# A change to a kernel

A Trainium2 kernel in raw Bass. Each change is traced through the code before it is run; then its result is given, and at the end why.

## The inputs

From the reference program:

~~~python
D_MODEL = 1024
BATCH = 1
SEQ = 512
DEPTH = 2
CHUNK = 64
N_A_LAYERS = DEPTH // 2
N_B_LAYERS = DEPTH - N_A_LAYERS
RWKV_HEAD = 64
RWKV_HEADS = D_MODEL // RWKV_HEAD
DECAY_LORA = 64
A_LORA = 64
GATE_LORA = 160
LNX_EPS = 64e-5
DA_HEAD_DIM = 64
DA_HEADS = D_MODEL // (2 * DA_HEAD_DIM)
DA_V_DIM = 2 * DA_HEAD_DIM
ROPE_DIM = DA_HEAD_DIM // 4
ROPE_THETA = 500000.0
Q_BLOCK = 128
SUBLN_EPS = 1e-5
D_FF = ((8 * D_MODEL + 3 * 256 - 1) // (3 * 256)) * 256
NORM_EPS = 1e-6
MIX_WIDTH = D_MODEL
BRANCH = MIX_WIDTH // 2
GLA_HEADS = 4
GLA_DK = BRANCH // 2 // GLA_HEADS
GLA_DV = BRANCH // GLA_HEADS
GLA_RANK = 16
GLA_TAU = 16.0
GLA_CHUNK = 64
SGU_GROUPS = 4
SGU_CHUNK = 128
SGU_CH = BRANCH // SGU_GROUPS
RET_HEADS = 4
RET_DK = BRANCH // 2 // RET_HEADS
RET_DV = BRANCH // RET_HEADS
RET_CHUNK = 128
ROPE_BASE = 10000.0
POOL_WINDOWS = (2, 4, 8, 16)
POOL_CH = BRANCH // len(POOL_WINDOWS)
DN_ALPHA = (2 * DEPTH) ** 0.25
DN_BETA = (8 * DEPTH) ** -0.25
LN_EPS = 1e-5
def setup_inputs(seed=0):
    out = dict(first_inputs(seed))
    for name, value in second_inputs(seed + 1).items():
        if name != "x":
            out[name + "_2"] = value
    return out
def setup_inputs(seed=0):
    import zlib
    import numpy as np
    out = dict(_drawn_inputs(seed))
    spreads = {}
    factors = {'rw_w1': 3.249,
     'rw_w2': 3.244,
     'rw_lnx_w': 3.751,
     'kv_g': 3.315,
     'k_norm_g': 5.156,
     'da_q_norm_g': 4.976,
     'da_lam_q2': 3.169,
     'da_subln_g': 5.336,
     'l0_b_a_2': 8.0,
     'l0_gla_norm_g_2': 3.67,
     'l0_sgu_ln_g_2': 8.0,
     'l0_sgu_ln_b_2': 31.238,
     'l0_b_s_2': 3.28,
     'l1_ret_norm_g_2': 3.806,
     'l1_pool_scale_2': 8.0,
     'l1_ln_b_2': 2.806}
    for name, (base, spread) in spreads.items():
        noise = np.random.default_rng([zlib.crc32(name.encode()), seed]).standard_normal(out[name].shape)
        drawn = base * np.exp(spread * noise) if base else spread * noise
        out[name] = __import__('jax').numpy.asarray(drawn.astype(out[name].dtype))
    for name, factor in factors.items():
        out[name] = (out[name] * factor).astype(out[name].dtype)
    return out
~~~

## The kernel

This version passes the check below. Parts that the changes do not touch are left out, as marked.

~~~python
from contextlib import ExitStack
import numpy as np
import concourse.bass as bass
from concourse import mybir
F32 = mybir.dt.float32
F32R = mybir.dt.float32r
BF16 = mybir.dt.bfloat16
I32 = mybir.dt.int32
ALU = mybir.AluOpType
ACT = mybir.ActivationFunctionType
AX = mybir.AxisListType
P = 128
S = 512
D = 1024
KT = D // P
TT = S // P
F = 2816
FT = F // P
HEADS, HN = 16, 64
# ... lines 20 to 23 left out
EXPW = float(np.exp(-0.5))
# ... lines 25 to 36 left out
NCST = C_ORDER + 16
# ... lines 38 to 148 left out
def make_plan():
# ... lines 150 to 171 left out
    for n, c in (("oq", 1), ("ok", 1), ("ov", 2), ("op", 2), ("ogd", 2), ("ogc", 2)):
# ... lines 173 to 207 left out
        self.before = {}
        self.user = {}
    def add(self, key, banks, eng):
        banks = (banks,) if isinstance(banks, int) else tuple(banks)
        self.n[eng] += 1
        self.info[key] = (banks, eng, len(self.order), self.n[eng])
        self.before[key] = [self.user[b] for b in banks if b in self.user]
        for b in banks:
            self.user[b] = ("job", key)
        self.order.append(key)
# ... lines 218 to 275 left out
ODD_BESIDE = ("op", "ogd", "ogc")
ODD_AT = {0: (("rt", 0),), 1: (("rt", 1),), 3: (("rt", 2),), 4: (("rt", 3),), 8: (("ks", 0),),
# ... lines 278 to 302 left out
TAIL = ([("X", NCH - 2)] + units_of_out(0, 1) + [("U", NCH - 2), ("center", 2)] + units_of_out(1, 3)
        + [("W", 1), ("SY", NCH - 2), ("spread", 2), ("scale", 2), ("bv", 3), ("YS", NCH - 2), ("yt", 2, 0)]
        + units_of_out(3, 5) + [("X", NCH - 1), ("yt", 2, 1)] + units_of_out(5, 6) + [("U", NCH - 1)]
        + units_of_out(6, 8) + [("Oe", 0), ("W", 2), ("SY", NCH - 1), ("YS", NCH - 1), ("vb", 3)])
END = (units_of_out(8, 16) + [("center", 3), ("spread", 3), ("yh", 2), ("W", 3), ("scale", 3), ("Oe", 1)]
       + units_of_out(16, 18) + [("yt", 3), ("yh", 3)] + units_of_out(18, 24))
def core_slots(tt):
# ... lines 310 to 324 left out
    for name in ("start", "X0", "N0", "center", "U0", "T0", "SY0", "N1", "spread", "YS0", "scale", "T1", "bv", "bt", "yt",
                 "N2", "X1", "T2", "U1", "N3", "SY1", "T3", "YS1", "vb", "N4", "Ak", "T4", "Rb", "T5", "bonT", "AV", "Rk",
                 "kt"):
        if not tt and name in BONUS_AFTER:
# ... lines 329 to 335 left out
        elif name in ("center", "spread", "scale", "yt") and tt >= 2:
# ... lines 337 to 345 left out
        if not tt and name in gates:
            out += [("G", gates[name])]
    return out
def make_jobs():
# ... lines 350 to 366 left out
    for tt in range(TT + 2):
# ... lines 368 to 475 left out
    j.step("oq")
    j.step("ok")
    for k in range(KT):
        j.add(("xT", 1, k), 4 + k % 2, "D")
    for n in ("ov", "op", "ogd", "ogc"):
        j.step(n)
    for n in range(48):
        for what, i in ODD_AT.get(n, ()):
# ... lines 484 to 486 left out
            elif what == "rt":
# ... lines 488 to 492 left out
            elif what in ("rmean", "rrb"):
                j.add((what, i), 6 + i % 2, "D")
            elif what == "sq" and i == 3:
                j.add(("rvar",), 4, "A")
# ... lines 497 to 502 stand in the diff
    return sum(NDMA.get(PL.slots[q][0], 2) for q in range(n % 2, n + 1, 2))
def regions(n, t):
    name = PL.slots[n][0]
    v = t[:, :].rearrange("p (k c) -> p k c", k=8)
# ... lines 507 to 519 left out
def build(nc, t, out):
    JB = make_jobs()
    ctx = ExitStack()
    with ctx:
# ... lines 524 to 538 left out
        def sem(name):
            return ctx.enter_context(nc.semaphore(name))
        x = sb("x", [P, KT, S])
        xf = sb("xf", [P, 2, S])
        rt = sb("rt", [P, S])
        cst = sb("cst", [P, NCST])
# ... lines 545 to 550 left out
        yshift, ymean, rstd = sb("yshift", [P, TT]), sb("ymean", [P, TT]), sb("rstd", [P, TT])
        ybias, ypart = sb("ybias", [P, TT]), sb("ypart", [P, TT])
# ... lines 553 to 571 left out
        a_ = here(arena + size([P, KT, S + 1], F32))
        prow = [a_("prow0", [P, P]), a_("prow1", [NROWS_B, P])]
        heads_f = a_("heads_f", [P, D])
        a_ = here(arena)
# ... lines 576 to 600 left out
        mixk = [rt, here(midf_at + size([P, len(CORE_MASKS), CH], F32))("mixk", [P, S])]
# ... lines 602 to 630 left out
        a_ = here(arena)
# ... lines 632 to 634 left out
        a_ = here(arena)
# ... lines 636 to 649 left out
        a_ = here(arena)
# ... lines 651 to 675 left out
        a_ = here(arena)
        omix = a_("omix", [P, KT, S])
        oqk = a_("oqk", [P, 4, S])
        ov = a_("ov", [P, TT, S])
        ogc = a_("ogc", [P, 4, S])
        ogd = a_("ogd", [P, 4, S])
# ... lines 682 to 688 left out
        pool16 = a_("pool16", [P, 16])
        wpl = a_("wpl", [P, 4, P])
        on_hi = a_("on_hi", [P, S], F32R)
        on_lo = a_("on_lo", [P, S], F32R)
        assert a_.spot[0] <= (end - 5 * size([P, S], F32)) // 32 * 32, (a_.spot[0] - end) / 2048
# ... lines 694 to 699 stand in the diff
        x_in = [sem(f"x_in{i}") for i in range(4)]
        heads_in = sem("heads_in")
        keep_in = sem("keep_in")
        lvl_in = sem("lvl_in")
        raw_full = [sem("raw_full0"), sem("raw_full1")]
# ... lines 705 to 708 left out
        job_done = sem("job_done")
# ... lines 710 to 752 left out
        pad_p = sem("pad_p")
        sv_ready = sem("sv_ready")
        gate_p = sem("gate_p")
        mix_a = sem("mix_a")
# ... lines 757 to 762 stand in the diff
        rot_done = sem("rot_done")
        r_state = sem("r_state")
        win_p, win_d = sem("win_p"), sem("win_d")
        omix_a = sem("omix_a")
        def bank(i, n=S):
            return psum[:, i, 0:n]
        def job_banks(key):
            return tuple(b % 8 for b in JB.info[key][0])
        def wait_done(eng, key):
            eng.wait_ge(job_done, JB.info[key][2] + 1)
# ... lines 773 to 788 left out
        def pcol(name, i=0, rows=slice(0, P)):
            return pv[rows, PV[name] + i:PV[name] + i + 1]
        def c_(name, n=P, o=0):
            return cst[:, CST[name] + o:CST[name] + o + n]
# ... lines 793 to 835 left out
        def token_rows(tt, k0=0, k1=KT):
            return x[:, k0:k1, P * tt:P * tt + P]
# ... lines 838 to 846 left out
        def _(sp):
            def weight_src(n):
# ... lines 849 to 852 left out
                inner = {"eq": ("l0_w_in_2", 0), "ek": ("l0_w_in_2", 256), "ev": ("l0_w_in_2", 512),
                         "ega": ("l0_w_in_2", 1024), "eu": ("l0_w_in_2", 1552), "esv": ("l0_w_in_2", 2064),
                         "egb": ("l0_w_in_2", 2576), "oq": ("l1_w_in_2", 0), "ok": ("l1_w_in_2", 256),
                         "ov": ("l1_w_in_2", 512), "ogc": ("l1_w_in_2", 1024), "op": ("l1_w_in_2", 1536),
                         "ogd": ("l1_w_in_2", 2048)}
# ... lines 858 to 875 left out
            def fill(n):
                if n >= 2:
                    sp.wait_ge(lo_ready, n - 1)
                for dst, src in weight_src(n):
                    sp.dma_start(dst, src).then_inc(raw_full[n % 2], 16)
# ... lines 881 to 883 left out
            def fill_ffn(layer):
                n0 = PL.first_slot[f"gu{layer}"]
                src = t["ffn_w_gu"][layer].rearrange("(k p) (g c) -> p k g c", p=P, g=2)
                with sp.Fori(0, FT // 2) as i:
                    for j in range(2):
                        sp.wait_ge(lo_ready, n0 + j - 1 + 2 * i)
                        d3 = wv(weight_raw[(n0 + j) % 2])
                        for g in range(2):
                            sp.dma_start(d3[:, :, P * g:P * g + P],
# ... lines 893 to 896 left out
                with sp.Fori(0, 2) as i:
                    for j in range(6):
                        sp.wait_ge(lo_ready, n0 + j - 1 + 6 * i)
                        ks = 8 if j % 3 < 2 else 6
                        for k0, k1 in ((0, 4), (4, ks)):
                            sp.dma_start(wv(weight_raw[(n0 + j) % 2])[:, k0:k1, :],
# ... lines 903 to 905 left out
            def fill_rows(i, rows):
                r = 0
                for name, n in rows:
                    src = t[name]
                    if name in ("k_norm_g", "da_q_norm_g"):
                        src = src if len(src.shape) == 1 else src[0]
                        for half in range(2):
                            sp.dma_start(prow[i][r:r + 1, 64 * half:64 * half + 64],
                                         src.rearrange("(a b) -> a b", a=1)).then_inc(rows_in[i], 16)
                    else:
                        dims = " ".join("abc"[:len(src.shape)])
                        flat = src.rearrange(f"{dims} -> ({dims})") if len(src.shape) > 1 else src
                        sp.dma_start(prow[i][r:r + n, :], flat.rearrange("(r c) -> r c", c=P)).then_inc(rows_in[i], 16)
                    r += n
            sp.dma_start(c_("ident"), t["c_main"][:, CST["ident"]:CST["ident"] + P]).then_inc(ident_in, 16)
            for i in range(4):
                sp.dma_start(xtok[:, :, 256 * i:256 * i + 256],
# ... lines 923 to 926 left out
            for i, name in enumerate(("da_lam_q1", "da_lam_k1", "da_lam_q2", "da_lam_k2")):
                sp.dma_start(lamr[0:1, 64 * i:64 * i + 64], t[name]).then_inc(lam_in, 16)
            fill(1)
            for i, name in enumerate(("rw_w1", "rw_a1")):
                sp.dma_start(first_raw[:, :, 64 * i:64 * i + 64], t[name][0].rearrange("(k p) c -> p k c", p=P)
                             ).then_inc(lora_in[0], 16)
            sp.dma_start(cst[:, P:NCST], t["c_main"][:, P:NCST]).then_inc(cst_in, 16)
            fill_rows(1, ROWS_B)
            sp.dma_start(heads_f[:, :], t["c_heads"]).then_inc(heads_in, 16)
            sp.dma_start(keep[:, :], t["c_keep"]).then_inc(keep_in, 16)
            wait_done(sp, ("xh", KT - 1))
            for i, name in enumerate(("rw_w2", "rw_a2")):
                sp.dma_start(second_raw[halves(i), :], t[name][0]).then_inc(lora_in[1], 16)
# ... lines 940 to 943 left out
            sp.wait_ge(mid_l, 2)
            sp.dma_start(lvl[:, :, :], t["c_levels"].rearrange("p (n c) -> p n c", c=CH)).then_inc(lvl_in, 16)
            fill_product("g2")
            wait_job(sp, ("T", TT - 1, 0, 1))
            fill(OUT_SLOT)
            wait_job(sp, ("AV", TT - 1))
# ... lines 950 to 953 left out
            wait_product(sp, "dn0")
            sp.dma_start(rope[:, :, :], t["c_rope"].rearrange("p (a s) -> p a s", a=2)).then_inc(rope_in, 16)
# ... lines 956 to 960 left out
            wait_product(sp, "dn1")
            sp.dma_start(keep_e[:, :], t["c_keep"]).then_inc(small_in, 16)
            sp.dma_start(wa2[:, :], t["l0_w_a2_2"]).then_inc(small_in, 16)
            sp.dma_start(ws[:, :, :], t["l0_w_s_2"].rearrange("g t s -> t g s")).then_inc(small_in, 16)
            sp.dma_start(bsr[0:1, :], t["l0_b_s_2"].rearrange("(a g) t -> a (g t)", a=1)).then_inc(small_in, 16)
            for name in ("elr", "ev", "esv", "eu", "egb", "ega", "eo"):
                fill_product(name)
            fill_product("oq")
            fill_product("ok")
            wait_product(sp, "eo")
            sp.dma_start(posi[:, :], t["positions_2"].to_broadcast([P, S])).then_inc(pos_in, 16)
            sp.dma_start(cret[:, :], t["c_ret"]).then_inc(odd_in, 16)
            sp.dma_start(wpl[:, :, :], t["l1_w_pool_2"].rearrange("g c d -> c g d")).then_inc(odd_in, 16)
            for name in ("ov", "op", "ogd", "ogc", "oo"):
                fill_product(name)
            wait_job(sp, ("rrb", 3))
            for i, name in enumerate(("l1_ln_g_2", "l1_ln_b_2")):
                src = t[name]
                dims = " ".join("abc"[:len(src.shape)])
# ... lines 980 to 986 stand in the diff
        @block.gpsimd
        def _(pool):
            seq = [0]
            def link(ins):
                seq[0] += 1
                ins.then_inc(pool_seq, 1)
                pool.wait_ge(pool_seq, seq[0])
# ... lines 994 to 1004 left out
            def low_product(name):
                for i in range(sum(1 for q in PL.slots if q[0] == name)):
                    low(PL.first_slot[name] + i)
# ... lines 1008 to 1026 left out
            for name in ("r", "g1", "v", "g2"):
                low_product(name)
# ... lines 1029 to 1053 left out
            for name in ("q", "kk", "kv", "ao"):
                low_product(name)
            low_ffn(1)
            low(PL.first_slot["eq"], cut=False)
            for name in ("ek", "elr", "ev", "esv", "eu", "egb", "ega"):
                low_product(name)
            wait_product(pool, "egb")
# ... lines 1061 to 1069 stand in the diff
            link(pool.memset(psh[:, :, 0:PAD], 0.0))
            wait_product(pool, "op")
            for g in range(4):
                if g >= 1:
                    pool.wait_ge(win_d, g)
# ... lines 1075 to 1079 left out
                                             src[:, PAD - sh:PAD - sh + S], ALU.add)
                    if i < g:
                        link(ins)
                    src = dst
                ins.then_inc(win_p, 1)
# ... lines 1085 to 1090 stand in the diff
            def link(ins):
                seq[0] += 1
                ins.then_inc(act_seq, 1)
                act.wait_ge(act_seq, seq[0])
            def ffn(layer):
# ... lines 1096 to 1139 left out
            def mix_first(v, mu, k):
                i = 8 * v + k
                if v == 0:
                    if k % 2 == 0:
                        empty(("xh", k), h_sb[:, k, 1:S + 1], scale=pcol("g_mix", k))
# ... lines 1145 to 1149 left out
                act.activation(mixed_at(k), h_sb[:, k, 1:S + 1], ACT.Copy,
                               scale=omu[:, 8 * mu + k:8 * mu + k + 1]).then_inc(mix_half, 1)
# ... lines 1152 to 1160 left out
            def norm_squares(i, v=None, early=None):
# ... lines 1162 to 1172 left out
                act.activation(rt[:, :], bank(6), ACT.Sqrt, bias=cst[:, C_EPS6:C_EPS6 + 1],
                               scale=1.0 / D).then_inc(job_a, 1)
# ... lines 1175 to 1193 left out
            def layer_norm(n):
# ... lines 1195 to 1199 left out
                for p in range(2):
                    k0, k1 = ((0, 6), (6, 8))[p]
                    for tt in range(TT):
                        if p == 0 and tt:
                            act.wait_ge(ln_sq, 2 * TT * n + tt)
                        elif p:
                            act.wait_ge(ln_sq, 2 * TT * n + TT)
                            act.wait_ge(ln_x, TT * n + tt + 1)
# ... lines 1208 to 1215 stand in the diff
                        act.activation(token_rows(tt), token_rows(tt), ACT.Identity, bias=ybias[:, tt:tt + 1],
                                       scale=rstd[:, tt:tt + 1]).then_inc(ln_za, 1)
                    for k in range(KT):
                        empty(("xF", k), x[:, k, :], ACT.Identity, bias=pcol("l0_ln_b_2", k),
                              scale=pcol("l0_ln_g_2", k))
                        wait_job(act, ("xF", k))
                        x_high1(XV["odd"], k, x)
                        if k == 5:
                            next_slot(PL.first["oq"])
            def odd_angles():
                act.wait_ge(ang_d, 1)
                act.activation(csn[:, 1, :], orw[:, 0, :], ACT.Sin)
                act.activation(csn[:, 0, :], orw[:, 0, :], ACT.Sin, scale=0.5).then_inc(ang_a, 1)
            act.wait_ge(ident_in, 16)
            act.activation(ybias[:, :], cst[:, 0:TT], ACT.Sqrt)
# ... lines 1231 to 1233 left out
            act.activation(ypart[:, :], ypart[:, :], ACT.Sqrt).then_inc(tok_root, 1)
# ... lines 1235 to 1243 left out
            def ring_first(j):
# ... lines 1245 to 1249 left out
                act.activation(mixed_at(j), h_sb[:, j % KT, 1:S + 1], ACT.Copy,
                               scale=omu[:, mu:mu + 1]).then_inc(ring_half, 1)
# ... lines 1252 to 1258 left out
            def low_rank(n, func):
                rows, key = halves(n), ("first", n)
                wait_done(act, key)
                act.activation(midf[rows, :], psum[rows, job_banks(key)[0], :], func).then_inc(job_a, 1)
                wait_job(act, key)
                act.activation(mid_hi[rows, :], midf[rows, :], ACT.Copy).then_inc(mid_h, 1)
            def sigmoids(slot):
                for m in SECOND_AT.get(slot, ()):
                    key, k = ("second", m), m % KT
                    wait_done(act, key)
                    act.activation((u0, af)[m // KT][:, k, :], bank(job_banks(key)[0]), ACT.Sigmoid,
                                   bias=pcol(("rw_w0", "rw_a0")[m // KT], k)).then_inc(job_a, 1)
# ... lines 1271 to 1276 left out
            def key_tile(k):
                act.activation(sgf[:, k % 2, :], kf[:, k, :], ACT.Square, scale=pcol("rw_k_k", k)).then_inc(sq_k, 1)
                act.wait_ge(w_sum, k + 1)
                act.activation(u0[:, k, :].rearrange("p (n c) -> p n c", c=CH)[:, :, 1:CH],
                               rf[:, k, :].rearrange("p (n c) -> p n c", c=CH)[:, :, 0:CH - 1], ACT.Exp,
                               scale=-EXPW).then_inc(w_exp, 1)
                if k >= 2:
                    act.wait_ge(key_d, 5 * (k - 2) + 5)
                act.activation(mixk[k % 2][:, :], af[:, k, :], ACT.Identity, bias=oka[:, k:k + 1],
                               scale=pcol("rw_k_a", k)).then_inc(k_gain, 1)
                act.activation(pchunk[:, k, :], rf[:, k, CH - 1:S:CH], ACT.Exp, scale=-EXPW)
                act.activation(grow[k % 2][:, :], rf[:, k, :], ACT.Exp, scale=EXPW).then_inc(k_grow, 1)
                act.wait_ge(k_grow, k + 1)
                act.activation(rf[:, k, :], rf[:, k, :], ACT.Exp, scale=-EXPW).then_inc(r_decay, 1)
# ... lines 1291 to 1312 left out
            for j in range(9, 16):
                ring_high(j)
                if j == 10:
                    low_rank(0, ACT.Tanh)
                    act.activation(ybias[:, :], cst[:, 0:TT], ACT.Sigmoid)
# ... lines 1318 to 1332 left out
            act.activation(sgf[:, 0, :], bank(4), ACT.Sqrt).then_inc(job_a, 1)
# ... lines 1334 to 1358 left out
            for h in range(2):
                at_ = CST["ident"] + CH * h
                ins = act.activation(TN0[halves(h), :, :, 0, :, :].rearrange("p g b k c -> p (g b) k c"),
                                     cst[halves(h), None, None, at_:at_ + CH].to_broadcast([CH, 4, 4, CH]), ACT.Copy)
            ins.then_inc(eye_ready, 1)
            for tt in range(TT + 2):
                for what, n, *lv in core_slots(tt):
                    if what == "B" and n == KT:
                        wait_done(act, ("bonus",))
                        act.activation(rt[0:16, :], psum[0:16, 5, :], ACT.Copy).then_inc(job_a, 1)
# ... lines 1369 to 1418 left out
                    elif what == "vb":
# ... lines 1420 to 1422 left out
                        for k in range(KT):
                            last = act.activation(rf[:, k, P * n:P * n + P],
                                                  psum[:, b + k // 4, P * (k % 4):P * (k % 4) + P], ACT.Identity,
                                                  bias=pcol("rw_lnx_b", k))
# ... lines 1427 to 1431 left out
                    elif what == "spread":
                        act.wait_ge(y_var, n + 1)
                        act.activation(per_head(1), per_head(1), ACT.Sqrt, bias=cst[:, C_EPSL:C_EPSL + 1],
                                       scale=1.0 / HN).then_inc(y_root, 1)
                    elif what == "W":
                        high(OUT_SLOT + n)
                    elif what == "yh":
                        for half in range(2 if n == TT - 1 else 1):
                            k = slice(4 * half, 4 * half + 4) if n == TT - 1 else slice(0, KT)
                            act.wait_ge(z_ready, n + half + 1)
# ... lines 1442 to 1452 left out
            def qk_part(n):
                for what, w, i in QK_AT.get(n, ()):
# ... lines 1455 to 1459 left out
                    elif what == "root":
# ... lines 1461 to 1466 left out
                        act.activation(rq if w == "q" else rk, bank(job_banks(key)[0]), ACT.Sqrt,
                                       bias=cst[:, C_EPS6:C_EPS6 + 1], scale=1.0 / HN).then_inc(job_a, 1)
# ... lines 1469 to 1480 left out
            def values_out(i, m):
                for r in range(2):
                    tt = 2 * m + r
                    ins = act.activation(av[:, tt, 256 * i:256 * i + 256],
                                         psum[:, step_banks(PL.first["kv"] + i)[m], 256 * r:256 * r + 256],
                                         ACT.Copy, scale=col[:, 24 + tt:25 + tt])
# ... lines 1487 to 1490 left out
            for p in range(N_UNITS + 2):
# ... lines 1492 to 1500 left out
                if p < N_UNITS:
# ... lines 1502 to 1504 left out
                    for sub in range(2):
                        q = 2 * (p % 3) + sub
                        ins = act.activation(Pb[:, q, 0:P * (tq + 1)], psum[:, b[sub], 0:P * (tq + 1)], ACT.Exp,
                                             bias=col[:, 4 + q:5 + q],
                                             scale=invq[:, tq, 2 * hd + sub:2 * hd + sub + 1],
# ... lines 1510 to 1523 left out
                if p == N_UNITS:
                    act.activation(ybias[:, :], cst[:, 0:TT], ACT.Sqrt)
            wait_done(act, ("osq",))
            act.activation(rt[:, :], bank(job_banks(("osq",))[0]), ACT.Sqrt, scale=1.0 / P
                           ).then_inc(job_a, 1)
            act.wait_ge(kn_f, 6)
            act.activation(n_hi[:, :], rt[:, :], ACT.Copy).then_inc(kn_h, 1)
# ... lines 1531 to 1550 left out
            for m in range(2):
                wait_done(act, ("za", m))
                ins = act.activation(gw[:, m, :], bank(job_banks(("za", m))[0]), ACT.Abs, bias=pcol("l0_b_a_2", m))
            link(ins)
            link(act.activation(gw[:, 0:2, :], gw[:, 0:2, :], ACT.Exp, scale=-1.0))
            act.activation(gw[:, 0:2, :], gw[:, 0:2, :], ACT.Ln, bias=cst[:, CST["ones"]:CST["ones"] + 1]
# ... lines 1557 to 1559 left out
            act.activation(gend[:, :, :], gcum[:, :, CH - 1:S:CH], ACT.Exp, scale=1.0 / 16)
            act.activation(gw[:, 0:2, :], gcum[:, :, :], ACT.Exp, scale=1.0 / 16)
            act.activation(gw[:, 2:4, :], gcum[:, :, :], ACT.Exp, scale=-1.0 / 16).then_inc(gl_a, 1)
            plain_last("esv", esv, func=ACT.Gelu_apprx_tanh)
            def even_part(n):
                for what, i in EVEN_AT.get(n, ()):
# ... lines 1566 to 1586 left out
                    elif what == "root":
                        for key, dst in (("gosq", rt[:, :]), ("svar", elr[:, :])):
                            wait_done(act, (key,))
                            act.activation(dst, bank(job_banks((key,))[0]), ACT.Sqrt,
                                           bias=cst[:, C_EPS5:C_EPS5 + 1], scale=1.0 / P).then_inc(job_a, 1)
                    elif what == "inv":
# ... lines 1593 to 1595 left out
                        act.activation(en_hi[:, :], (rt[:, :], elr[:, :])[i], ACT.Copy).then_inc(kn_h, 1)
# ... lines 1597 to 1613 left out
            plain_last("oq", oqk, ahead=False)
            plain_last("ok", oqk[:, 2:4, :])
            plain_last("ov", ov, tokens=True)
            def odd_part(n):
                for what, i in ODD_AT.get(n, ()):
# ... lines 1619 to 1628 left out
                    elif what == "inv":
                        wait_done(act, ("rvar",))
                        act.activation(rt[:, :], bank(job_banks(("rvar",))[0]), ACT.Sqrt,
                                       bias=cst[:, C_EPS5:C_EPS5 + 1], scale=1.0 / P).then_inc(job_a, 1)
                        act.wait_ge(kn_f, 9)
                        act.activation(on_hi[:, :], rt[:, :], ACT.Copy).then_inc(kn_h, 1)
# ... lines 1635 to 1637 left out
            for p_, (name, dst, func) in enumerate((("op", opp[:, :, PAD:PAD + S], ACT.Copy),
                                                    ("ogd", ogd, ACT.Silu), ("ogc", ogc, ACT.Silu))):
# ... lines 1640 to 1645 left out
        def _(dve):
            seq = [0]
            def link(ins):
                seq[0] += 1
                ins.then_inc(dve_seq, 1)
                dve.wait_ge(dve_seq, seq[0])
# ... lines 1652 to 1666 left out
            def norm_scale(i):
                wait_job(dve, ("rms", i))
                dve.reciprocal(rt[:, :], rt[:, :]).then_inc(rt_ready, 1)
# ... lines 1670 to 1684 left out
            def out_add(s):
                cols, t0 = OUT_AT[s]
                dve.wait_ge(kstep, step_end(s))
                for m in range(2):
                    rows = x[:, 2 * cols + m, t0:t0 + 256]
                    last = dve.tensor_tensor(rows, rows, psum[:, step_banks(s)[m], 0:256], ALU.add)
# ... lines 1691 to 1704 left out
            def ffn(layer):
                s0 = PL.first[f"gu{layer}"]
                with dve.Fori(0, FT // 2) as i:
                    for j in range(2):
                        b = step_banks(s0 + j)
                        dve.wait_ge(kstep, step_end(s0 + j) + 16 * i)
                        dve.tensor_tensor(sgate[:, j, :], rt[:, :], bank(b[0]), ALU.mult).then_inc(ff_raw, 1)
                        dve.tensor_tensor(xf[:, j, :], rt[:, :], bank(b[1]), ALU.mult).then_inc(step_d, 1)
# ... lines 1713 to 1720 left out
            def new_state(old, new, key):
                b = bank(job_banks(key)[0]).rearrange("p (h c) -> p h c", h=4)
                for half in range(2):
                    own = c_("blk")[:, 64 * half:64 * half + 1]
                    if old is not None:
                        ins = dve.scalar_tensor_tensor(out=new[:, half:4:2, :], in0=b[:, half:4:2, :], scalar=own,
                                                       in1=old[:, half:4:2, :], op0=ALU.mult, op1=ALU.add)
                    else:
                        ins = dve.tensor_scalar(new[:, half:4:2, :], b[:, half:4:2, :], own, None, ALU.mult)
# ... lines 1730 to 1735 left out
            def layer_norm(n):
                name = ("eo", "oo")[n]
                wait_job(dve, ("xT", n, KT - 1))
                for i in range(4):
# ... lines 1740 to 1742 left out
                    for tt in range(TT):
# ... lines 1744 to 1747 left out
                        rows = token_rows(tt, 2 * i, 2 * i + 2)
                        ins = dve.scalar_tensor_tensor(
                            out=rows, in0=rows, scalar=ALPHA,
# ... lines 1751 to 1764 left out
                link(dve.tensor_reduce(ymean[:, :], ysum[:, :, :], AX.X, ALU.add))
                link(dve.tensor_scalar(ymean[:, :], ymean[:, :], -1.0 / D, None, ALU.mult))
                dve.wait_ge(ln_shift, n + 1)
                link(dve.tensor_tensor(ybias[:, :], ymean[:, :], yshift[:, :], ALU.subtract))
                link(dve.tensor_tensor(ybias[:, :], ybias[:, :], ybias[:, :], ALU.mult))
                dve.wait_ge(ln_sq, 2 * TT * (n + 1))
                link(dve.tensor_reduce(ypart[:, :], ysq[:, :, :], AX.X, ALU.add))
                dve.scalar_tensor_tensor(out=ypart[:, :], in0=ypart[:, :], scalar=1.0 / D, in1=ybias[:, :], op0=ALU.mult,
                                         op1=ALU.subtract).then_inc(ln_var, 1)
                def product_with_gain(tt, half):
                    rows = token_rows(tt, 4 * half, 4 * half + 4)
                    dve.scalar_tensor_tensor(out=rows, in0=rows, scalar=ymean[:, tt:tt + 1],
                                             in1=bank(job_banks(("gb", half))[0]).rearrange("p (k c) -> p k c", c=P),
                                             op0=ALU.add, op1=ALU.mult).then_inc(ln_t, 1)
                if n:
                    for half in range(2):
                        wait_done(dve, ("gb", half))
# ... lines 1782 to 1796 stand in the diff
                    for half in range(2):
                        dve.wait_ge(ln_t, 2 * tt + half + 1)
                        if tt == 0:
                            wait_done(dve, ("gb", 2 + half))
                        dve.scalar_tensor_tensor(
                            out=ost[:, tt, S * half:S * half + S].rearrange("p (k c) -> p k c", c=P),
                            in0=token_rows(tt, 4 * half, 4 * half + 4), scalar=rstd[:, tt:tt + 1],
                            in1=bank(job_banks(("gb", 2 + half))[0]).rearrange("p (k c) -> p k c", c=P),
                            op0=ALU.mult, op1=ALU.add).then_inc(ln_out, 1)
            def head_inverse(key, count, hi, lo):
                wait_job(dve, key)
                dve.reciprocal(rt[:, :], rt[:, :]).then_inc(kn_f, 1)
                dve.wait_ge(kn_h, count)
                dve.tensor_tensor(lo[:, :], rt[:, :], hi[:, :].bitcast(F32), ALU.subtract).then_inc(kn_l, 1)
# ... lines 1811 to 1822 left out
            dve.reciprocal(rstd[:, :], ypart[:, :]).then_inc(tok_inv, 1)
            dve.wait_ge(tok_inv, 1)
            for tt in range(TT):
                ins = dve.tensor_scalar(dg[:, tt, :], c_("ident"), rstd[:, tt:tt + 1], None, ALU.mult)
# ... lines 1827 to 1848 left out
            def mid_low(n, rows):
                dve.wait_ge(mid_h, n)
                dve.tensor_tensor(mid_lo[rows, :], midf[rows, :], mid_hi[rows, :].bitcast(F32),
# ... lines 1852 to 1943 left out
            for tt in range(TT + 2):
                for what, n, *lv in core_slots(tt):
# ... lines 1946 to 2023 left out
                    elif what == "scale":
# ... lines 2025 to 2029 left out
                    elif what == "yt":
# ... lines 2031 to 2042 left out
                        def gated(k):
                            rows = tile_of(rf, n)[:, k, :]
                            dve.tensor_tensor(rows, rows, tile_of(gate, n)[:, k, :], ALU.mult).then_inc(z_ready, 1)
# ... lines 2046 to 2062 left out
                    elif what == "yh" and n == TT - 1:
                        for half in range(2):
                            k = slice(4 * half, 4 * half + 4)
                            dve.wait_ge(yh_ready, n + half + 1)
# ... lines 2067 to 2082 left out
            def scaled(name, dst, steps):
                for i in steps:
                    s = PL.first[name] + i
                    dve.wait_ge(kstep, step_end(s))
                    for m in range(2):
                        ins = dve.tensor_tensor(dst[:, 2 * i + m, :], rt[:, :], bank(step_banks(s)[m]), ALU.mult)
# ... lines 2089 to 2291 left out
            wait_product(dve, "ok")
            dve.wait_ge(odd_in, 32)
            dve.memset(est[0][:, :, :], 0.0).then_inc(r_state, 1)
            def odd_part(n):
                for what, i in ODD_AT.get(n, ()):
# ... lines 2297 to 2350 left out
                    elif what == "pool":
                        wait_product(dve, "ogd")
                        dve.scalar_tensor_tensor(out=omix[:, 4 + i, :], in0=ps, scalar=pcol("l1_pool_scale_2", i),
                                                 in1=ogd[:, i, :], op0=ALU.mult, op1=ALU.mult).then_inc(job_d, 1)
# ... lines 2355 to 2374 left out
        def _(pe):
            order = [0]
            def begin(key):
                assert JB.order[order[0]] == key, (JB.order[order[0]], key)
                order[0] += 1
                wait_banks(pe, key)
                return job_banks(key)[0]
# ... lines 2382 to 2512 left out
            def low_rank(i):
                def part(k):
# ... lines 2515 to 2528 left out
                    for m in SECOND_AT.get(slot, ()):
                        n, c = m // KT, slice(P * (m % KT), P * (m % KT) + P)
                        rows = halves(n)
# ... lines 2532 to 2537 left out
            for i in range(4):
                if i == 1:
# ... lines 2540 to 2542 left out
                    pe.transpose(psum[:, b, 0:NROWS_B], prow[1][:, :],
                                 cst[0:NROWS_B, CST["ident"]:CST["ident"] + NROWS_B]).then_inc(job_done, 1)
# ... lines 2545 to 2578 left out
            for tt in range(TT + 2):
                for what, n, *lv in core_slots(tt):
# ... lines 2581 to 2598 left out
                    elif what in ("N", "T"):
# ... lines 2600 to 2608 left out
                        def rows(q, r):
# ... lines 2610 to 2652 left out
                    elif what == "bonT":
                        wait_job(pe, ("bonus",))
                        b = begin(("bonT", 0))
                        for i in range(TT):
                            ins = pe.transpose(psum[:, b, 16 * i:16 * i + 16], rt[0:16, P * i:P * i + P],
# ... lines 2658 to 2759 left out
            pe.matmul(psum[:, b, 0:2], cst[0:1, CST["ones"]:CST["ones"] + P], col[0:1, 14:16], start=True,
                      stop=True).then_inc(job_done, 1)
            def qk_part(n):
                for what, w, i in QK_AT.get(n, ()):
# ... lines 2764 to 2779 left out
                    elif what == "tq":
                        wait_job(pe, ("hsq", "q", 0))
                        b = begin(("tq",))
                        for tt in range(TT):
                            ins = pe.matmul(psum[:, b, 16 * tt:16 * tt + 16], xf[:, 1, P * tt:P * tt + P],
                                            cst[:, C_ORDER:C_ORDER + 16], start=True, stop=True,
# ... lines 2786 to 2798 left out
            for tt in range(TT):
                ins = pe.matmul(psum[:, b, tt:tt + 1], rt[0:1, P * tt:P * tt + P],
                                cst[0:1, CST["ones"]:CST["ones"] + 1], start=True, stop=True)
# ... lines 2802 to 2827 left out
            def scores(i):
# ... lines 2829 to 2832 left out
                for sub in range(2):
                    rows = slice(64 * sub, 64 * sub + 64)
                    ins = pe.matmul(psum[:, b + sub, 0:P * (tq + 1)], aq[rows, hd, P * tq:P * tq + P],
                                    ak[rows, hd, 0:P * (tq + 1)], start=True, stop=True)
# ... lines 2837 to 2921 left out
            def keys_and_scores(name, tt, qk):
# ... lines 2923 to 2928 left out
                for half in range(2):
                    rows = slice(64 * half, 64 * half + 64)
                    for m in range(2):
                        ins = pe.matmul(psum[:, b + half, P * m:P * m + P], qk[rows, 2 + m, tk], qk[rows, m, tk],
                                        start=True, stop=True)
                ins.then_inc(job_done, 1)
            def state_update(key, tt, rows, v):
                b = begin(key)
                for h in range(4):
                    ins = pe.matmul(psum[:, b, P * h:P * h + P], kt2[rows, tt % 2, P * (h // 2):P * (h // 2) + P],
                                    v[rows, tt, P * h:P * h + P], start=True, stop=True)
# ... lines 2940 to 2951 left out
            def even_part(n):
                for what, i in EVEN_AT.get(n, ()):
# ... lines 2954 to 2993 left out
                    elif what == "sg":
# ... lines 2995 to 2997 left out
                        for tt in range(TT):
                            o = psum[:, b, P * tt:P * tt + P]
                            pe.matmul(o, svt[:, i % 2, P * tt:P * tt + P], wsT[:, i, :], start=True, stop=False)
                            ins = pe.matmul(o, cst[0:1, CST["ones"]:CST["ones"] + P], bsr[0:1, P * i:P * i + P],
# ... lines 3002 to 3008 left out
            pe.wait_ge(ln_za, 2)
# ... lines 3010 to 3014 left out
            product("oq", XV["odd"])
            features(PL.first["ok"], parts=lambda k: to_tokens(1, k))
            product("ov", None, tokens)
            pe.wait_ge(odd_in, 32)
            def odd_part(n):
                for what, i in ODD_AT.get(n, ()):
                    if what == "rt":
                        wait_product(pe, "ok")
                        b = begin(("rt", i))
# ... lines 3024 to 3027 left out
                    elif what == "ru":
                        wait_job(pe, ("rkt", i))
                        state_update(("ru", i), i, slice(0, P), ov)
                    elif what == "ro":
                        wait_job(pe, ("rs", i))
                        pe.wait_ge(r_state, i + 1)
                        outputs(("ro", i), i, slice(0, P), est[i % 2], oqi, ov)
# ... lines 3035 to 3056 left out
                        pe.wait_ge(kn_l, 9)
                        b = begin(("rrb", i))
                        two(bank(b), heads_r[:, P * i:P * i + P], (on_hi[:, :], on_lo[:, :])).then_inc(job_done, 1)
            for i in range(6):
                name = ODD_BESIDE[i // 2]
# ... lines 3062 to 3069 stand in the diff
        "rw_w_v", "rw_w_o", "rw_w0", "rw_w1", "rw_w2", "rw_a0",
        "rw_a1", "rw_a2", "rw_g1", "rw_g2", "rw_k_k", "rw_k_a",
        "rw_r_k", "rw_lnx_w", "rw_lnx_b", "kv_g", "kv_w", "k_norm_g",
        "da_w_q", "da_q_norm_g", "da_lam_q1", "da_lam_k1", "da_lam_q2", "da_lam_k2",
        "da_subln_g", "da_w_o", "ffn_w_gu", "ffn_w_down", "positions_2", "l0_w_in_2",
# ... lines 3075 to 3094 left out
~~~

## The check

Each version is built for the chip and then run in the instruction-level simulator with its race detector on. The run must end, and the outputs must be finite and agree with the reference within bounds. A version can fail by a data race, a semaphore race, a deadlock, NaN or inf, wrong values, a read of memory that it has not written, or a refusal by the build. The simulator fills memory that was never written with NaN and refuses most reads of bytes that still belong to an earlier tile.

## Change 1, to the kernel above

~~~diff
--- before.py
+++ after.py
@@ -497,6 +497,8 @@
     j.step("oo")
     for i in range(4):
         j.add(("gb", i), 4 + i, "D")
+    for i in range(4):
+        j.add(("gc", i), i, "A")
     return j
 NDMA = {"g1": 1, "elr": 1}
 def raw_count(n):
@@ -694,6 +696,7 @@
         a_ = here(arena)
         ost = a_("ost", [P, TT, D])
         last_rows = a_("last_rows", [1, 2 * D])
+        gbs = a_("gbs", [P, 4, S])
         psum = ctx.enter_context(nc.psum_tensor("psum", [P, 8, S], F32))
         ident_in, cst_in = sem("ident_in"), sem("cst_in")
         rows_in = [sem("rows_in0"), sem("rows_in1")]
@@ -757,6 +760,7 @@
         ln_x, ln_shift, ln_sq, ln_var = sem("ln_x"), sem("ln_shift"), sem("ln_sq"), sem("ln_var")
         ln_root, ln_scale, ln_zd, ln_za = sem("ln_root"), sem("ln_scale"), sem("ln_zd"), sem("ln_za")
         ln_half = sem("ln_half")
+        gb_sb, ln_last = sem("gb_sb"), sem("ln_last")
         ln_t, ln_out, rows_last = sem("ln_t"), sem("ln_out"), sem("rows_last")
         odd_in, pos_in = sem("odd_in"), sem("pos_in")
         ang_d, ang_a = sem("ang_d"), sem("ang_a")
@@ -980,7 +984,10 @@
                 flat = src.rearrange(f"{dims} -> ({dims})") if len(src.shape) > 1 else src
                 sp.dma_start(last_rows[0:1, D * i:D * i + D], flat.rearrange("(r c) -> r c", r=1)).then_inc(rows_last, 16)
             for tt in range(TT):
-                sp.wait_ge(ln_out, 2 * tt + 2)
+                if tt < TT - 1:
+                    sp.wait_ge(ln_out, 2 * tt + 2)
+                else:
+                    sp.wait_ge(ln_last, 2)
                 sp.dma_start(out.rearrange("a (t p) d -> p (a t) d", p=P)[:, tt, :], ost[:, tt, :]
                              ).then_inc(out_sem, 16)
             sp.wait_ge(out_sem, 16 * TT)
@@ -1061,9 +1068,10 @@
             for g in range(4):
                 pool.tensor_tensor(mix[:, 4 + g, :], mix[:, 4 + g, :], egb[:, g, :], ALU.mult).then_inc(gate_p, 1)
             low_product("eo")
+            low_product("oq")
             wait_product(pool, "eo")
             pool.memset(opp[:, :, 0:PAD], 0.0).then_inc(pad_p, 1)
-            for name in ("oq", "ok", "ov", "op", "ogd"):
+            for name in ("ok", "ov", "op", "ogd"):
                 low_product(name)
             pool.wait_ge(pad_p, 1)
             pool.wait_ge(rot_done, 4)
@@ -1085,6 +1093,17 @@
                 if g in (1, 3):
                     low(PL.first_slot["ogc"] + g // 2)
             low_product("oo")
+            pool.wait_ge(ln_za, TT - 1)
+            pool.wait_ge(gb_sb, 2)
+            for half in range(2):
+                rows = token_rows(TT - 1, 4 * half, 4 * half + 4)
+                ins = pool.tensor_tensor(rows, rows, gbs[:, half, :].rearrange("p (k c) -> p k c", c=P), ALU.mult)
+            link(ins)
+            pool.wait_ge(gb_sb, 4)
+            for half in range(2):
+                pool.tensor_tensor(ost[:, TT - 1, S * half:S * half + S].rearrange("p (k c) -> p k c", c=P),
+                                   token_rows(TT - 1, 4 * half, 4 * half + 4),
+                                   gbs[:, 2 + half, :].rearrange("p (k c) -> p k c", c=P), ALU.add).then_inc(ln_last, 1)
         @block.scalar
         def _(act):
             seq = [0]
@@ -1208,8 +1227,18 @@
                         act.activation(junk[:, 2 * tt:2 * tt + 2, :] if p else junk[:, k0:k1, :],
                                        token_rows(tt, k0, k1), ACT.Square, bias=yshift[:, tt:tt + 1],
                                        accum_out=ysq[:, tt, p:p + 1]).then_inc(ln_sq, 1)
+                    if p == 0:
+                        act.activation(rt[:, 0:TT], cst[:, 0:TT], ACT.Sqrt)
                 act.wait_ge(ln_var, n + 1)
                 act.activation(ypart[:, :], ypart[:, :], ACT.Sqrt, bias=cst[:, C_EPS5:C_EPS5 + 1]).then_inc(ln_root, 1)
+                if n:
+                    for i in range(4):
+                        if i == 2:
+                            act.wait_ge(ln_scale, 2)
+                            act.activation(token_rows(TT - 1), token_rows(TT - 1), ACT.Identity,
+                                           bias=ybias[:, TT - 1:TT], scale=rstd[:, TT - 1:TT]).then_inc(ln_za, 1)
+                        wait_done(act, ("gc", i))
+                        act.activation(gbs[:, i, :], bank(job_banks(("gc", i))[0]), ACT.Copy).then_inc(gb_sb, 1)
                 if n == 0:
                     act.wait_ge(ln_scale, 1)
                     for tt in range(2, TT):
@@ -1782,15 +1811,15 @@
                         product_with_gain(0, half)
                 dve.wait_ge(ln_root, n + 1)
                 link(dve.reciprocal(rstd[:, :], ypart[:, :]))
+                dve.tensor_tensor(ybias[:, :], ymean[:, :], rstd[:, :], ALU.mult).then_inc(ln_scale, 1)
                 if n == 0:
-                    dve.tensor_tensor(ybias[:, :], ymean[:, :], rstd[:, :], ALU.mult).then_inc(ln_scale, 1)
                     for tt in range(2):
                         dve.tensor_scalar(token_rows(tt), token_rows(tt), ymean[:, tt:tt + 1], rstd[:, tt:tt + 1],
                                           ALU.add, ALU.mult).then_inc(ln_zd, 1)
                     for k in range(KT):
                         x_low1(XV["odd"], k, x)
                     return
-                for tt in range(TT):
+                for tt in range(TT - 1):
                     for half in range(2):
                         if tt:
                             product_with_gain(tt, half)
@@ -3062,8 +3091,9 @@
                 features(PL.first[name] + i % 2, parts=lambda k: odd_part(8 * i + k), tiles=MIX_ORDER if i == 5 else None)
             product("oo", XV["oddmix"], tokens)
             pe.wait_ge(rows_last, 32)
-            for i in range(4):
-                b = begin(("gb", i))
+            for i in range(8):
+                b = begin(("gbgc"[i // 4 * 2:i // 4 * 2 + 2], i % 4))
+                i = i % 4
                 pe.matmul(bank(b), cst[0:1, CST["ones"]:CST["ones"] + P], last_rows[0:1, S * i:S * i + S], start=True,
                           stop=True).then_inc(job_done, 1)
 _INS = ["x", "g_mix", "g_ffn", "rw_mu", "rw_w_r", "rw_w_k",
~~~

### Trace

1. The diff, in order.
   - `make_jobs`: four jobs `("gc", i)` on banks 0..3, engine "A", after the gb jobs on 4..7.
   - `gbs` [P,4,S] allocated after `ost` and `last_rows`.
   - Semaphores `gb_sb`, `ln_last`.
   - SP: the last output row block waits `ln_last` 2 in place of `ln_out` 8.
   - Pool: `low_product("oq")` moves ahead of `wait_product(pool, "eo")` and the `opp` memset.
   - Pool tail: multiply and add for token block 3, on x, `gbs`, `ost`.
   - ACT: a Sqrt into `rt[:, 0:TT]` after pass p == 0, for both norms; in norm 1 an in-place Identity on block 3 and four copies from banks 0..3 to `gbs`.
   - DVE: the `ybias` product and `ln_scale` run for both norms; the final loop covers blocks 0..2.
   - PE: eight broadcast matmuls instead of four.

2. Job order and names. PE runs i = 0..7. At i = 0, `"gbgc"[0:2]` is "gb"; at i = 3 it is still "gb", index 3; at i = 4, `"gbgc"[2:4]` is "gc", index 0; at i = 7, "gc", 3. This equals the `j.add` order, so `begin`'s assertion holds. Rebinding `i = i % 4` does not disturb the range iterator. The matmul then reads `last_rows[S*i : S*i+S]`: indices 0,1 are l1_ln_g_2, 2,3 are l1_ln_b_2. All lie inside 2*D = 2048.

3. Could gc overwrite a bank still being read? `begin` calls `wait_banks`, which uses `before[key]`, the recorded last user of each bank. Banks 0..3 were last held by earlier jobs or the "oo" steps, consumed by DVE in `layer_norm(1)`. The release lines are left out of the print, but `layer_norm` is shared with n = 0, whose banks are reused afterwards. DVE consumes all oo steps before its first `wait_done(dve, ("gb", half))`, and PE issues gb without any new wait. No cycle appears. The ACT jobs raise `gb_sb` rather than `job_a`, and no later job takes those banks or calls `wait_job` on gc, so no count is missed. Meanwhile DVE reads 4..7 while ACT reads 0..3, which are different banks.

4. Where does `gbs` lie? `ost` is 4*1024*4 = 16 KiB per partition, `last_rows` 8 KiB, `gbs` 4*512*4 = 8 KiB: arena +24 to +32 KiB. In the odd layout `omix` is +0..16, `oqk` +16..24, `ov` +24..32. So `gbs` covers exactly `ov`. The printed readers of `ov` are PE products, `state_update` and `outputs`. ACT writes `gbs[:, i]` after `wait_done(act, ("gc", i))`, a later PE matmul; the Trainium skill's TensorE page says matmuls complete in program order. The reuse is ordered. The arena already held more than 32 KiB in the odd layout, so space is not exceeded.

5. ACT tail counts. `ln_za`: norm 0 raises it for tt = 2,3, giving 2, which PE waits for (`pe.wait_ge(ln_za, 2)`). Norm 1 adds one, giving 3 = TT - 1, Pool's threshold. Both come from ACT in order, and the third comes only after norm 1 data that depends on PE passing its wait. `ln_scale`: norm 0 gives 1, norm 1 gives 2, both from DVE; ACT waits 1 then 2. ACT waits `ln_scale` 2 only after copies 0 and 1; DVE needs `ln_root` 2, already raised before those copies, plus gb 0 and 1. No circle.

6. Hazards of the in-place Identity on `token_rows(3)`. Earlier ACT squares read these columns; DVE waits `ln_sq` at 2*TT*(n+1) = 16 before `ln_var`, and ACT waits `ln_var` 2, so all squares have ended. DVE's x writes precede `ln_x`. `rstd` is finished through `link` before `ybias`, whose increment is `ln_scale`. DVE's loop reaches columns 0..383 only, and Identity uses 384..511. The value is x*rstd + ymean*rstd = (x + ymean)*rstd, where `ymean` holds minus the mean. That matches the original once gain and bias follow.

7. Pool tail. Its operands x, `gbs`, `ost` are all SBUF, which GpSimd may use. Pool waits `ln_za` 3 and `gb_sb` 2: gains are written. Multiplies cover k 0..3 with `gbs[:,0]` and k 4..7 with `gbs[:,1]`. Is linking only the second multiply enough for the first? The skill's TensorE page gives GpSimd strict FIFO per Q7 core, and the second instruction completes only when all eight cores are done, hence the first is done too. `gb_sb` 4 then covers the bias copies. `ost[:, 3]` lies at +12..16 KiB over `omix[:, 6:8]`; those were read to make the oo operand, whose product feeds the statistics behind `ln_scale` 2.

8. Output. Pool raises `ln_last` twice, on the two halves of `ost[:, 3]`, and SP waits for 2. Blocks 0..2 wait 2, 4, 6 on `ln_out`, and DVE now raises exactly 6. `out_sem` still gets four increments of 16.

9. `low_product("oq")` moved early. Could Pool block on something that needs its later memset? `oq` is one step of 256 columns. SP fills "oq" before its own wait on "eo"; the fill threshold `lo_ready` n - 1 is met by earlier Pool slots in the same order. Slot release depends on PE and ACT running eo, neither of which needs the `opp` padding. The memset still follows `wait_product(pool, "eo")`, and `pad_p` is raised by it before the op work. The order of slots through Pool stays eo, oq, ok. The body of `low` is left out, but nothing printed couples it to `pad_p`.

10. The new write to `rt[:, 0:4]`. Does anyone hold live data there? In norm 0 the last printed use is the gosq inverse: ACT copies it to `en_hi`, DVE reads it for the low part, then DVE enters `layer_norm(0)`. At p == 0 ACT already waited `ln_sq` and DVE-produced x rows, which follow that DVE read in its strict FIFO. In norm 1 the last use is the rvar inverse, `on_hi` and the low part, before rrb and oo. The next reader of `rt` after norm 0 is the rvar reciprocal, after a full rewrite by ACT. The source is the identity block, so the roots are of 0 and 1 and finite. Whether left-out angle code uses `rt` cannot be seen.

11. Weighing. Counts, banks, layouts and values agree throughout. The riskiest new access is `gbs` written over `ov`, closed by `wait_done(act, ("gc", i))` behind all PE reads; next is the `rt` scratch write, ordered by DVE's earlier signals. No fault follows from the printed lines, so the forecast is that it passes, with residual doubt on left-out users of `rt` and on the release of the oo banks.

Verdict before the run: it passes the check (chance of passing: 82 in 100).

### Result

The version passed the check.

## Why change 1 passed

A near version failed with a data race:

~~~text
PsumBankConflict: PSUM bank conflict (core 0): Activation READ(psum) and the earlier DVE READ(psum) both use PSUM bank 4, partitions 0-31, and nothing orders them: the earlier instruction is DVE instruction #1250 and engine Activation is only synchronized with DVE instructions through #1249.
[cut]
~~~

From that version to this one:

~~~diff
--- before.py
+++ after.py
@@ -498,4 +498,6 @@
     for i in range(4):
         j.add(("gb", i), 4 + i, "D")
+    for i in range(4):
+        j.add(("gc", i), i, "A")
     return j
 NDMA = {"g1": 1, "elr": 1}
@@ -1236,6 +1238,6 @@
                             act.activation(token_rows(TT - 1), token_rows(TT - 1), ACT.Identity,
                                            bias=ybias[:, TT - 1:TT], scale=rstd[:, TT - 1:TT]).then_inc(ln_za, 1)
-                        wait_done(act, ("gb", i))
-                        act.activation(gbs[:, i, :], bank(job_banks(("gb", i))[0]), ACT.Copy).then_inc(gb_sb, 1)
+                        wait_done(act, ("gc", i))
+                        act.activation(gbs[:, i, :], bank(job_banks(("gc", i))[0]), ACT.Copy).then_inc(gb_sb, 1)
                 if n == 0:
                     act.wait_ge(ln_scale, 1)
@@ -3090,6 +3092,7 @@
             product("oo", XV["oddmix"], tokens)
             pe.wait_ge(rows_last, 32)
-            for i in range(4):
-                b = begin(("gb", i))
+            for i in range(8):
+                b = begin(("gbgc"[i // 4 * 2:i // 4 * 2 + 2], i % 4))
+                i = i % 4
                 pe.matmul(bank(b), cst[0:1, CST["ones"]:CST["ones"] + P], last_rows[0:1, S * i:S * i + S], start=True,
                           stop=True).then_inc(job_done, 1)
~~~

The riskiest spot is the PSUM read of the broadcast rows by a second engine. DVE reads gb banks 4 to 7 in `product_with_gain` and the output instruction. Meanwhile ACT copies gain and bias into `gbs`, and nothing orders ACT against those DVE reads.

This version gives ACT its own copies: `j.add(("gc", i), i, "A")` puts them on banks 0 to 3. PE fills them in the eight-trip loop, and ACT waits `wait_done(act, ("gc", i))` before reading `job_banks(("gc", i))[0]`.

The near version waited on `("gb", i)` and read bank 4 + i. That wait orders ACT after PE only. Its message reports an Activation READ of bank 4, with ACT synchronized through DVE #1249 and the earlier DVE READ being #1250. The pair is likely ACT's copy of gb 0 and `product_with_gain(0, 0)`, with #1249 the instruction that raises `ln_var`.

The deciding rule is in the message, and the Trainium skill's PSUM page agrees: two engines on one bank and quadrant collide, even read against read. The page reports this as measured on trn2. This kernel itself was not run on a chip.

The trace in hindsight. The forecast was right. Step 3 decided it: "DVE reads 4..7 while ACT reads 0..3, which are different banks" names the separation that the near version lacked, though it gave this one sentence and step 11 ranked the `gbs` and `rt` writes above it.



Step 3 rested on left-out release lines for banks 0 to 3 and on DVE's left-out reads of the oo steps; step 9 on the body of `low`; step 10 on left-out users of `rt`; step 6 on the lines that raise `ln_x`. The pass settles these doubts for the simulator's check.

To carry over. When a second engine takes over part of a computation fed from PSUM, check whether both engines read the same bank and quadrant without an order between them, since waiting for the matmul that filled it does not order the two readers.
